# A change to a kernel

A Trainium2 kernel in raw Bass. Each change is traced through the code before it is run; then its result is given, and at the end why.

## The inputs

From the reference program:

~~~python
D_MODEL = 1024
BATCH = 1
SEQ = 512
DEPTH = 1
HEAD_DIM = 64
N_ATTN_HEADS = 8
ATTN_WIDTH = N_ATTN_HEADS * HEAD_DIM
N_CONV_GROUPS = 8
CONV_WIDTH = D_MODEL - ATTN_WIDTH
CONV_K = 3
IN_WIDTH = 3 * ATTN_WIDTH + 3 * CONV_WIDTH
DILATED_BRANCHES = ((128, 1), (512, 4), (2048, 16))
MAX_HALF = max(w // 2 for w, _ in DILATED_BRANCHES)
Q_BLOCK = 128
N_EXPERTS = 32
TOP_K = 4
D_FF = D_MODEL
SWIGLU_ALPHA = 1.702
SWIGLU_LIMIT = 7.0
EXPERT_BLOCK = 256
RMS_EPS = 1e-5
NEG_INF = -1e30
kernel_name = "hybrid_dilated_attn_shortconv_moe_encoder"
_drawn_inputs = setup_inputs
def setup_inputs(seed: int = 0) -> dict:
    key = jax.random.key(seed)
    ks = jax.random.split(key, 16)
    f32 = jnp.float32
    def gain(k, n):
        return jnp.ones((DEPTH, n), f32) + 0.02 * jax.random.normal(k, (DEPTH, n), f32)
    return {
        "x": jax.random.normal(ks[0], (BATCH, SEQ, D_MODEL), f32),
        "mix_norm_g": gain(ks[1], D_MODEL),
        "w_in": jax.random.normal(ks[2], (DEPTH, D_MODEL, IN_WIDTH), f32) * D_MODEL ** -0.5,
        "conv_w": jax.random.normal(ks[3], (DEPTH, CONV_K, CONV_WIDTH), f32) * CONV_K ** -0.5,
        "attn_out_norm_g": gain(ks[4], ATTN_WIDTH),
        "conv_out_norm_g": gain(ks[5], CONV_WIDTH),
        "w_out": jax.random.normal(ks[6], (DEPTH, D_MODEL, D_MODEL), f32) * D_MODEL ** -0.5,
        "ffn_norm_g": gain(ks[7], D_MODEL),
        "w_router": jax.random.normal(ks[8], (DEPTH, D_MODEL, N_EXPERTS), f32) * D_MODEL ** -0.5,
        "b_router": 0.01 * jax.random.normal(ks[9], (DEPTH, N_EXPERTS), f32),
        "w_gate_up": jax.random.normal(ks[10], (DEPTH, N_EXPERTS, D_MODEL, 2 * D_FF), f32) * D_MODEL ** -0.5,
        "b_gate_up": 0.01 * jax.random.normal(ks[11], (DEPTH, N_EXPERTS, 2 * D_FF), f32),
        "w_down": jax.random.normal(ks[12], (DEPTH, N_EXPERTS, D_FF, D_MODEL), f32) * D_FF ** -0.5,
        "b_down": 0.01 * jax.random.normal(ks[13], (DEPTH, N_EXPERTS, D_MODEL), f32),
        "final_norm_g": jnp.ones((D_MODEL,), f32) + 0.02 * jax.random.normal(ks[14], (D_MODEL,), f32),
    }
def setup_inputs(seed=0):
    import zlib
    import numpy as np
    out = dict(_drawn_inputs(seed))
    spreads = {}
    factors = {'b_gate_up': 8.0, 'b_down': 8.0, 'final_norm_g': 2.873}
    for name, (base, spread) in spreads.items():
        noise = np.random.default_rng([zlib.crc32(name.encode()), seed]).standard_normal(out[name].shape)
        drawn = base * np.exp(spread * noise) if base else spread * noise
        out[name] = __import__('jax').numpy.asarray(drawn.astype(out[name].dtype))
    for name, factor in factors.items():
        out[name] = (out[name] * factor).astype(out[name].dtype)
    return out
~~~

## The kernel

This version passes the check below. Parts that the changes do not touch are left out, as marked.

~~~python
from contextlib import ExitStack
import math
import concourse.bass as bass
from concourse import mybir
P = 128
F32 = mybir.dt.float32
F32R = mybir.dt.float32r
I32 = mybir.dt.int32
U32 = mybir.dt.uint32
ALU = mybir.AluOpType
ACT = mybir.ActivationFunctionType
AX = mybir.AxisListType
SEQ, D_MODEL = 512, 1024
TT = SEQ // P
KD = D_MODEL // P
HEADS, HEAD_DIM = 8, 64
# ... lines 17 to 20 left out
E, TOPK = 32, 4
# ... lines 22 to 26 left out
RAW = 12
GU_CHUNKS = D_MODEL // P
DN_CHUNKS = D_FF // (2 * P)
JOB = GU_CHUNKS + DN_CHUNKS
IN_FLIGHT = 3
BODY = 1
TURNS = BODY * JOB // RAW
FIRST = 2
TILE = 96
GROUP = 32
GROUPS = TILE // GROUP
ENGINES = 16
RUN = TILE // ENGINES
QUARTER = D_MODEL // 4
COLS = P // GROUP
ROUNDS = -(-SEQ // TILE)
PLACES = (ROUNDS + 1) * E
ROWS = TILE * PLACES
NONE = 65535
# ... lines 46 to 56 left out
def build(nc, x, mix_norm_g, w_in, conv_w, attn_out_norm_g, conv_out_norm_g, w_out, ffn_norm_g,
          w_router, b_router, w_gate_up, b_gate_up, w_down, b_down, final_norm_g, out):
    chunks = front_chunks()
    N_IN = len(chunks)
    N_FRONT = N_IN + D_MODEL // (2 * P)
    tiles_of = [TT if c[0] == "v" else 2 for c in chunks]
    first_tile = [sum(tiles_of[:i]) for i in range(N_IN + 1)]
    xn_rows = nc.dram_tensor("xn_rows", (SEQ, D_MODEL), F32, kind="Internal").ap()
    lists = nc.dram_tensor("lists", (ROWS, 2), U32, kind="Internal").ap()
    sum_rows = nc.dram_tensor("sum_rows", (SEQ, D_MODEL), F32, kind="Internal").ap()
    ctx = ExitStack()
    def sb(name, shape, dt=F32):
        return ctx.enter_context(nc.sbuf_tensor(name, shape, dt))
    def sem(name):
        return ctx.enter_context(nc.semaphore(name))
    def overlay(offset, *tensors):
        with ExitStack() as c:
            if offset:
                c.enter_context(nc.sbuf_tensor(f"before_{tensors[0][0]}", [P, offset // 4], F32))
            got = [c.enter_context(nc.sbuf_tensor(n, s, d)) for n, s, d in tensors]
        return got if len(got) > 1 else got[0]
    with ctx:
        raw01 = sb("raw01", [P, RAW_FRONT, CHUNK])
# ... lines 80 to 85 stand in the diff
        g_merge = sb("g_merge", [P, KD])
        g_ffn = sb("g_ffn", [P, KD])
        conv_c = sb("conv_c", [P, 3, NC_])
        stats = sb("stats", [P, 64])
        ss_x, std_x, rstd_x = (stats[:, TT * i:TT * i + TT] for i in range(3))
# ... lines 91 to 93 left out
        ss_s = sb("ss_s", [P, TT, KD])
        max_s = sb("max_s", [P, HEADS * TT])
        neg_max = sb("neg_max", [P, HEADS * TT])
        den = sb("den", [P, HEADS * TT])
        rden = sb("rden", [P, HEADS * TT])
        ones = sb("ones", [P, P])
        gather_list = sb("gather_list", [P, 4], U32)
# ... lines 101 to 106 stand in the diff
        K, W = 1024, 896
        merged = overlay(0, ("merged", [P, KD, SEQ], F32))
        sq_x = overlay(0, ("sq_x", [P, D_MODEL], F32))
        xnT_hi, xnT_lo = overlay(16 * K, ("xnT_hi", [P, KD, SEQ], F32R), ("xnT_lo", [P, KD, SEQ], F32R))
        qk_hi, qk_lo = overlay(48 * K, ("qk_hi", [P, 2, 2, SEQ], F32R), ("qk_lo", [P, 2, 2, SEQ], F32R))
        v_sb = overlay(64 * K, ("v_sb", [P, TT, AW], F32))
        x_sb = overlay(64 * K, ("x_sb", [P, TT, D_MODEL], F32))
        probs, pT = overlay(80 * K, ("probs", [P, TT, SEQ], F32), ("pT", [P, 2, TT, SEQ], F32))
        diff, step4, step16, seen, seen_b, seen_c = overlay(
            80 * K, ("diff", [P, W], I32), ("step4", [P, W], I32), ("step16", [P, W], I32),
            ("seen", [P, W], F32), ("seen_b", [P, W], F32), ("seen_c", [P, W], F32))
        absd, log_m, bias_h, gb_sb, gc_sb, u_sb, z_sb, sq_sb, tap = overlay(
            104 * K, ("absd", [P, W], F32), ("log_m", [P, W], F32), ("bias_h", [P, 2, W], F32),
            ("gb_sb", [P, SEQ], F32), ("gc_sb", [P, SEQ], F32), ("u_sb", [P, 2, SEQ], F32),
            ("z_sb", [P, SEQ + 2], F32), ("sq_sb", [P, 2, SEQ], F32), ("tap", [P, SEQ], F32))
        mT_hi, mT_lo = overlay(16 * K, ("mT_hi", [P, KD, SEQ], F32R), ("mT_lo", [P, KD, SEQ], F32R))
        x1 = overlay(48 * K, ("x1", [P, TT, D_MODEL], F32))
# ... lines 124 to 130 stand in the diff
         iota_e, turn_f, part_i, part_f, before, cnt_f, token, token_1) = overlay(
            92 * K, ("logits", [P, TT, E], F32), ("top_v", [P, TT, 8], F32), ("top_i", [P, TT, 8], U32),
            ("top_f", [P, TT, TOPK], F32), ("gexp", [P, TT, TOPK], F32), ("gsum", [P, 2, TT], F32),
            ("chosen", [P, TT, TOPK, E], F32), ("mask", [P, TT, E], F32), ("rank", [P, TT, E], F32),
            ("dest_f", [P, TT * TOPK], F32), ("dest", [P, TT * TOPK], U32),
            ("entry", [P, TT * TOPK, 2], U32), ("iota_e", [P, E], F32), ("turn_f", [P, TT * TOPK], F32),
            ("part_i", [P, TT * TOPK], I32), ("part_f", [P, TT * TOPK], F32),
            ("before", [P, P], F32), ("cnt_f", [P, 4], F32),
            ("token", [P, TT], F32), ("token_1", [P, TT], F32))
# ... lines 140 to 146 stand in the diff
        y_out, raw_c, raw_d = overlay(64 * K, ("y_out", [P, D_MODEL], F32), ("raw_c", [P, 2, CHUNK], F32),
                                      ("raw_d", [P, 1, CHUNK], F32))
        b_dn, b_row, b_gu, raw_a, raw_e = overlay(98 * K, ("b_dn", [P, 2 * D_FF], F32), ("b_row", [P, 2, QUARTER], F32),
                                     ("b_gu", [P, 2, QUARTER], F32), ("raw_a", [P, 2, CHUNK], F32),
                                     ("raw_e", [P, 1, CHUNK], F32))
        g_fin_row = overlay(92 * K, ("g_fin_row", [P, D_MODEL], F32))
        with ExitStack() as expert_banks:
            gu_bank = expert_banks.enter_context(nc.psum_tensor("gu_bank", [P, GROUPS, 512], F32))
        bank = [ctx.enter_context(nc.psum_tensor(f"bank{i}", [P, 512], F32)) for i in range(8)]
# ... lines 156 to 184 left out
        router_ready = sem("router_ready")
# ... lines 186 to 193 left out
        pick_1_ready, places_1_ready, list_1_ready = sem("pick_1_ready"), sem("places_1_ready"), sem("list_1_ready")
        entry_made, entry_ready = sem("entry_made"), sem("entry_ready")
        extra_ready = sem("extra_ready")
        lists_emptied, lists_ready, lists_held = sem("lists_emptied"), sem("lists_ready"), sem("lists_held")
        b_gu_loaded, b_dn_loaded = sem("b_gu_loaded"), sem("b_dn_loaded")
        b_gu_spread, b_dn_spread = sem("b_gu_spread"), sem("b_dn_spread")
        w_loaded = [sem(f"w_loaded{i}") for i in range(RAW)]
# ... lines 201 to 207 stand in the diff
        y_taken, y_ready = sem("y_taken"), sem("y_ready")
        scatter_list_loaded, y_stored = sem("scatter_list_loaded"), sem("y_stored")
        g_fin_loaded = sem("g_fin_loaded")
        sum_loaded = [sem(f"sum_loaded{t}") for t in range(TT)]
        ss_f_ready, var_f_ready, std_f_ready = sem("ss_f_ready"), sem("var_f_ready"), sem("std_f_ready")
        rstd_f_ready, out_ready, out_stored = sem("rstd_f_ready"), sem("out_ready"), sem("out_stored")
        def raw_slot(m):
            for ring in (raw01, raw_a, raw_d, raw_b, raw_e, raw_c):
                if m < ring.shape[1]:
                    return ring[:, m, :]
                m -= ring.shape[1]
        def gu_chunk(n, i):
            return i if n == 0 else n * JOB - DN_CHUNKS + i
        def dn_chunk(n, i):
            return n * JOB + 2 * GU_CHUNKS + i
# ... lines 223 to 226 left out
        assert BODY * JOB == TURNS * RAW
        def expert(j):
            return j % E if isinstance(j, int) else j & (E - 1)
        def round_(j):
            return j // E if isinstance(j, int) else j >> (E.bit_length() - 1)
        def fixed(eng, value):
            return value if isinstance(value, int) else eng.snap(eng.to_reg(value))
        def job_no(eng, n, b):
            return fixed(eng, later(n, b, BODY))
        def turns_of(eng, b):
            return [fixed(eng, later(16 * (turn + 1), b, 16 * TURNS)) for turn in range(TURNS + 2)]
# ... lines 238 to 247 left out
        def bodies(eng):
            eng.wait_ge(extra_ready, 1)
            extra = eng.value_load(extra_sb[0:1, 0:1], min_val=0, max_val=ROUNDS - 1)
            jobs = extra * E + (E - FIRST + BODY - 1)
# ... lines 252 to 259 left out
        block = ctx.enter_context(nc.Block())
        @block.sync
        def _(sp):
            for t in range(TT):
                sp.dma_start(x_sb[:, t, :], x[0, t * P:(t + 1) * P, :]).then_inc(x_loaded[t], 16)
            w_in_v = w_in[0].rearrange("(k p) n -> p k n", p=P)
            for s in range(N_FRONT):
                if s >= RAW_FRONT:
                    sp.wait_ge(front_hi, s - RAW_FRONT + 1)
                    sp.wait_ge(front_lo, s - RAW_FRONT + 1)
                slot = raw01[:, s % RAW_FRONT, :]
                for n in range(2):
                    if s < N_IN:
                        c = chunks[s][1 + n]
                        src = w_in_v[:, :, c * P:(c + 1) * P]
                        dst = slot.rearrange("p (k two n) -> p k two n", k=KD, two=2)[:, :, n, :]
                    else:
                        c = 2 * (s - N_IN) + n
                        src, dst = w_out[0, c * P:(c + 1) * P, :], slot[:, n * D_MODEL:(n + 1) * D_MODEL]
# ... lines 279 to 285 stand in the diff
                             w_down[0, e].rearrange("(p i h) n -> i p (h n)", p=P, i=DN_CHUNKS)[i])\
                  .then_inc(w_loaded[m % RAW], 16)
            def wait_slot(m, b, turns):
                used = fixed(sp, later(m - (RAW - 1), b, BODY * JOB)) if m >= RAW else 0
                if m >= RAW:
                    sp.wait_ge(w_used, used)
                    return
                if m < RAW_FRONT:
                    s = N_IN + m
                    sp.wait_ge(front_hi, s + 1)
                    sp.wait_ge(front_lo, s + 1)
                elif m == RAW_FRONT:
                    sp.wait_ge(conv_ready, NC_)
                    sp.wait_ge(sq_attn_summed, NA)
                    sp.wait_ge(sq_conv_summed, NC_)
                    sp.wait_ge(scores_taken, HEADS * TT)
                elif m == RAW_FRONT + 2:
                    sp.wait_ge(lists_emptied, 16)
                elif m == RAW_FRONT + 3:
                    wait_used(sp, N_FRONT - 1)
                elif m == RAW_FRONT + 5:
                    sp.wait_ge(ss_1_ready, TT)
                elif m == RAW_FRONT + 6:
                    sp.wait_ge(router_ready, TT)
            def job(n, b=0):
                j, turns = job_no(sp, n, b), turns_of(sp, b)
                e, before_e = fixed(sp, expert(j)), fixed(sp, expert(j - 1))
                for i in range(GU_CHUNKS):
# ... lines 314 to 327 left out
            sp.wait_ge(extra_ready, 1)
            sp.wait_ge(lists_ready, 16 * TT * TOPK)
            sp.dma_start(g_fin_row[:, :], final_norm_g.partition_broadcast(P)).then_inc(g_fin_loaded, 16)
            stored, used = (fixed(sp, later(FIRST * n, count, BODY * n)) for n in (16, JOB))
            sp.wait_ge(y_stored, stored)
            sp.wait_ge(w_used, used)
            for t in range(TT):
                sp.dma_start(raw01[:, t, 0:D_MODEL], sum_rows[t * P:(t + 1) * P, :]).then_inc(sum_loaded[t], 16)
            for t in range(TT):
                sp.wait_ge(out_ready, t + 1)
                sp.dma_start(out[0, t * P:(t + 1) * P, :], raw01[:, t, 0:D_MODEL]).then_inc(out_stored, 16)
            sp.wait_ge(out_stored, 16 * TT)
        @block.gpsimd
        def _(pool):
# ... lines 342 to 348 left out
            pool.memset(ident[:, :], 0.0).then_inc(ident_cleared, 1)
# ... lines 350 to 359 left out
            for m in range(2, len(BRANCHES) + 1):
                made(pool.tensor_scalar(seen_b[:, :], seen[:, :], float(m), math.log(m) * inv,
                                        ALU.is_equal, ALU.mult))
                pool.tensor_tensor(log_m[:, :], log_m[:, :], seen_b[:, :], ALU.add).then_inc(log_m_made, 1)
# ... lines 364 to 380 left out
            for dst, src in per_p:
                pool.dma_start(dst, src, allow_slow_non_contiguous=True).then_inc(params_loaded, 16)
            def convolve(c):
                dst = merged[:, NA + c, :]
                pool.wait_ge(proj_taken, conv_tile(CONV_DONE[c]) + 1)
                made(pool.tensor_tensor(z_sb[:, 1:SEQ + 1], gc_sb[:, :], u_sb[:, c % 2, :], ALU.mult))
                made(pool.tensor_scalar(dst, z_sb[:, 0:SEQ], conv_c[:, 0, c:c + 1], None, ALU.mult))
                for i in (1, 2):
                    made(pool.tensor_scalar(tap[:, :], z_sb[:, i:SEQ + i], conv_c[:, i, c:c + 1], None, ALU.mult))
                    made(pool.tensor_tensor(dst, dst, tap[:, :], ALU.add))
                pool.tensor_tensor(dst, dst, gb_sb[:, :], ALU.mult).then_inc(conv_ready, 1)
# ... lines 392 to 404 left out
            made(pool.memset(empty[:, :], NONE))
            pool.dma_start(lists.rearrange("(p r) c -> p (r c)", p=P), empty[:, :]).then_inc(lists_emptied, 16)
            pool.iota(iota_e[:, :], pattern=[[1, E]], base=0, channel_multiplier=0,
                      allow_small_or_imprecise_dtypes=True).then_inc(consts_made, 1)
            pool.iota(token[:, :], pattern=[[P, TT]], base=-NONE, channel_multiplier=1,
# ... lines 410 to 412 left out
                               pattern=[[1, P]], channel_multiplier=-1).then_inc(consts_made, 1)
            made(pool.memset(entry[:, :, :], 0))
            pool.iota(entry[:, :, 0].bitcast(I32), pattern=[[P, TT], [0, TOPK]], base=0, channel_multiplier=1)\
                .then_inc(entry_made, 1)
# ... lines 417 to 443 stand in the diff
                pool.wait_ge(x1_stored, 16 * TT)
                pool.wait_ge(lists_ready, 16 * TT * TOPK)
                pool.indirect_dma_start(out=sum_rows, in_=y_out[0:TILE, :], in_offset=None,
                                        out_offset=bass.IndirectOffsetOnAxis(ap=scatter_list[0:TILE, 0:1], axis=0),
                                        bounds_check=last_token, oob_is_err=False,
                                        compute_op=ALU.add).then_inc(y_stored, 16)
# ... lines 450 to 452 left out
            def take_scatter_list(j, at):
                if not (isinstance(j, int) and j == 0):
                    pool.wait_ge(y_stored, j * 16)
                take_list(scatter_list, 2, at, scatter_list_loaded)
            pool.wait_ge(x_got_cleared, 1)
            pool.wait_ge(xn_stored, 16 * TT)
            pool.wait_ge(list_1_ready, 1)
            gather_rows()
            last_place = pool.to_reg(ROWS - 1)
            pool.wait_ge(lists_emptied, 16)
            pool.wait_ge(entry_made, 1)
            pool.wait_ge(entry_ready, 1)
            for n in range(TT * TOPK):
                pool.indirect_dma_start(out=lists, out_offset=bass.IndirectOffsetOnAxis(ap=dest[:, n:n + 1], axis=0),
                                        in_=entry[:, n, :], in_offset=None, bounds_check=last_place,
# ... lines 468 to 474 stand in the diff
                if n > 1:
                    dn_loads = scatter(j - 2, lambda: fixed(pool, j * 16))
                else:
                    dn_loads = j * 16
                pool.wait_ge(b_dn_loaded, dn_loads)
                at = list_at(j - 1)
                spread_dn()
                take_scatter_list(j - 1, at)
# ... lines 483 to 487 left out
            end = fixed(pool, later(FIRST, count, BODY))
            dn_loads = fixed(pool, later(FIRST * 16, count, BODY * 16))
            at = scatter(end - 2, lambda: list_at(end - 1))
            pool.wait_ge(b_dn_loaded, dn_loads)
# ... lines 492 to 499 stand in the diff
                          allow_slow_non_contiguous=True).then_inc(g_mix_loaded, 16)
            act.wait_ge(ones_made, 1)
            act.activation(std_x[:, 0:1], ones[:, 0:1], ACT.Sqrt)
            for t in range(TT + 1):
# ... lines 504 to 524 left out
            for k in range(KD):
# ... lines 526 to 634 left out
            for t in range(TT):
                act.activation(xn[:, t, :], x1[:, t, :], ACT.Copy, scale=rstd_1[:, t:t + 1]).then_inc(xn_scaled, 1)
            act.wait_ge(gate_shift_ready, 1)
            act.activation(gexp[:, :, :], gexp[:, :, :], ACT.Exp).then_inc(gate_exp_ready, 1)
            for t in range(TT):
# ... lines 640 to 643 left out
                act.dma_start(xn_rows[t * P:(t + 1) * P, :], xn[:, t, :]).then_inc(xn_stored, 16)
            def turned(j, dst, bank_ready, ready):
                for g in range(2):
                    act.wait_ge(bank_ready, j * 2 + (g + 1))
                    act.activation(dst[:, g * TT:(g + 1) * TT, :].rearrange("p k n -> p (k n)"), bank[6 + g][:, 0:TT * TILE],
                                   ACT.Copy).then_inc(ready, 1)
# ... lines 650 to 654 left out
            def scale_y(j):
                act.wait_ge(scatter_list_loaded, j + 1)
                act.wait_ge(y_taken, j + 1)
                act.activation(y_out[0:TILE, :], y_out[0:TILE, :], ACT.Copy,
                               scale=scatter_list[0:TILE, 1:2].bitcast(F32)).then_inc(y_ready, 1)
            turned(0, xT, got_turned, xT_ready)
            sigmoid(0)
            def job(n, b=0):
                j = job_no(act, n, b)
                load_bias_gu(j)
# ... lines 665 to 673 stand in the diff
                for n in range(FIRST, FIRST + BODY):
                    job(n, b)
            end = fixed(act, later(FIRST, count, BODY))
            scale_y(end - 2)
            load_bias_dn(end - 1)
            scale_y(end - 1)
            act.activation(std_f[:, 0:1], ss_1[:, 0:1], ACT.Sqrt)
            for t in range(TT):
# ... lines 682 to 684 left out
                act.activation(y_out[:, :], raw01[:, t, 0:D_MODEL], ACT.Square, accum_out=ss_f[:, t:t + 1])\
# ... lines 686 to 689 left out
        def _(dve):
# ... lines 691 to 696 left out
            place, turned = absd[:, 0:GROUP], absd[:, GROUP:2 * GROUP]
            did(dve.memset(place[:, 0:1], 0.0))
            wide = 1
            while wide < GROUP:
                did(dve.tensor_scalar(place[:, wide:2 * wide], place[:, 0:wide], float(wide), None, ALU.add))
                wide *= 2
            did(dve.transpose(turned, place))
            dve.wait_ge(ident_cleared, 1)
            for q in range(P // GROUP):
                rows = slice(q * GROUP, (q + 1) * GROUP)
# ... lines 707 to 718 left out
            def near():
                dve.wait_ge(bits_ready, 3)
                dve.tensor_scalar(seen[:, :], absd[:, :], float(half[0]), None, ALU.is_le).then_inc(near_ready, 1)
# ... lines 722 to 724 left out
            def first_bias():
                dve.wait_ge(log_m_made, len(BRANCHES) - 1)
                dve.scalar_tensor_tensor(bias_h[:, 0, :], absd[:, :], -2.0 ** (-8.0 / HEADS) * HEAD_DIM ** 0.5,
                                         log_m[:, :], ALU.mult, ALU.add).then_inc(first_bias_ready, 1)
# ... lines 729 to 751 left out
            for k in range(KD):
                dve.wait_ge(xnT_hi_ready, k + 1)
                dve.scalar_tensor_tensor(xnT_lo[:, k, :], bank[k][:, :], g_mix[:, k:k + 1], xnT_hi[:, k, :],
                                         ALU.mult, ALU.subtract).then_inc(xnT_lo_ready, 1)
# ... lines 756 to 784 left out
            for h in range(HEADS):
# ... lines 786 to 807 left out
                for t in range(TT):
                    dve.tensor_scalar(probs[:, t, :], probs[:, t, :], rden[:, h * TT + t:h * TT + t + 1], None,
                                      ALU.mult).then_inc(probs_ready, 1)
# ... lines 811 to 820 left out
            def split_merged(k):
                dve.wait_ge(mT_hi_ready, k + 1)
                dve.scalar_tensor_tensor(mT_lo[:, k, :], merged[:, k, :], g_merge[:, k:k + 1], mT_hi[:, k, :],
                                         ALU.mult, ALU.subtract).then_inc(mT_lo_ready, 1)
# ... lines 825 to 831 left out
            dve.tensor_reduce(ss_g, bank[7][:, 0:TT * KD].rearrange("p (t g k) -> p t g k", t=TT, g=2),
                                  AX.X, ALU.add).then_inc(sums_taken, 1)
            dve.wait_ge(sums_taken, 1)
            dve.tensor_scalar(std_g, ss_g, 1.0 / AW, EPS, ALU.mult, ALU.add).then_inc(var_g_ready, 1)
# ... lines 836 to 839 left out
            for t in range(TT):
                for n in range(2):
                    dve.wait_ge(mix_ready, 2 * t + n + 1)
                    dst = x1[:, t, n * 512:(n + 1) * 512]
                    dve.scalar_tensor_tensor(dst, bank[2 * t + n][:, :], rstd_g[:, 2 * t:2 * t + 1], dst,
                                             ALU.mult, ALU.add).then_inc(mix_taken, 1)
# ... lines 846 to 849 left out
            def add_conv(t):
                for n in range(2):
# ... lines 852 to 854 left out
                    dve.scalar_tensor_tensor(dst, bank[2 * t + n][:, :], rstd_g[:, 2 * t + 1:2 * t + 2], dst,
                                             ALU.mult, ALU.add).then_inc(mix_taken, 1)
# ... lines 857 to 869 left out
            dve.tensor_scalar(std_1, ss_1, 1.0 / D_MODEL, EPS, ALU.mult, ALU.add).then_inc(var_1_ready, 1)
# ... lines 871 to 874 left out
            for t in range(TT):
                dve.wait_ge(router_ready, t + 1)
                did(dve.scalar_tensor_tensor(logits[:, t, :], bank[2 * t][:, 0:E], rstd_1[:, t:t + 1], b_r[:, :],
                                             ALU.mult, ALU.add))
                did(dve.max(top_v[:, t, :], logits[:, t, :]))
                did(dve.max_index(top_i[:, t, :], top_v[:, t, :], logits[:, t, :]))
                did(dve.tensor_copy(top_f[:, t, :], top_i[:, t, 0:TOPK]))
                did(dve.tensor_tensor(chosen[:, t, :, :], iota_e[:, :].unsqueeze(1).to_broadcast([P, TOPK, E]),
                                      top_f[:, t, :].unsqueeze(2).to_broadcast([P, TOPK, E]), ALU.is_equal))
                dve.tensor_reduce(mask[:, t, :], chosen[:, t, :, :].rearrange("p k e -> p e k"), AX.X, ALU.add)\
                   .then_inc(mask_ready, 1)
            dve.tensor_tensor(gexp[:, :, :], top_v[:, :, 0:TOPK], top_v[:, :, 0:1].to_broadcast([P, TT, TOPK]),
                              ALU.subtract).then_inc(gate_shift_ready, 1)
            def gain_xn(t):
                dve.wait_ge(xn_scaled, t + 1)
                dve.tensor_tensor(xn[:, t, :], xn[:, t, :], g_ffn_row[:, :], ALU.mult).then_inc(xn_dve_ready, 1)
# ... lines 891 to 894 left out
            did(dve.tensor_copy(rank[:, :, :], bank[1][:, 0:TT * E].rearrange("p (t e) -> p t e", t=TT)))
            dve.wait_ge(iota_n_made, 1)
            for t in range(TT):
                dve.tensor_scalar(pick[:, t, :], iota_n[:, :], rank[:, t, 0:1], mask[:, t, 0:1],
                                  ALU.is_equal, ALU.mult).then_inc(pick_ready, 1)
# ... lines 900 to 913 stand in the diff
                did(dve.scalar_tensor_tensor(turn_f[:, :], dest_f[:, :], float(r * TILE), turn_f[:, :],
                                             ALU.is_ge, ALU.add))
            did(dve.tensor_copy(part_i[:, :], dest_f[:, :]))
            did(dve.tensor_scalar(part_i[:, :], part_i[:, :], ENGINES.bit_length() - 1, None, ALU.arith_shift_right))
            did(dve.tensor_copy(part_f[:, :], part_i[:, :]))
            did(dve.scalar_tensor_tensor(dest_f[:, :], dest_f[:, :], float(RUN * PLACES),
                                         top_f[:, :, :].rearrange("p t k -> p (t k)"), ALU.mult, ALU.add))
            did(dve.scalar_tensor_tensor(dest_f[:, :], part_f[:, :], float((1 - RUN * ENGINES) * PLACES), dest_f[:, :],
                                         ALU.mult, ALU.add))
            did(dve.scalar_tensor_tensor(dest_f[:, :], turn_f[:, :], float(E - RUN * PLACES), dest_f[:, :],
                                         ALU.mult, ALU.add))
            did(dve.tensor_copy(dest[:, :], dest_f[:, :]))
            dve.wait_ge(gate_exp_ready, 1)
            did(dve.tensor_reduce(gsum[:, 0, :], gexp[:, :, :], AX.X, ALU.add))
            did(dve.reciprocal(gsum[:, 1, :], gsum[:, 0, :]))
            dve.wait_ge(entry_made, 1)
            for t in range(TT):
                ins = dve.tensor_scalar(entry[:, t * TOPK:(t + 1) * TOPK, 1].bitcast(F32), gexp[:, t, :],
                                        gsum[:, 1, t:t + 1], None, ALU.mult)
            ins.then_inc(entry_ready, 1)
            dve.wait_ge(counts_ready, 1)
            did(dve.tensor_reduce(cnt_f[:, 0:1], bank[5][:, 0:E], AX.X, ALU.max))
            did(dve.tensor_scalar(cnt_f[:, 1:2], cnt_f[:, 0:1], float(TILE), None, ALU.is_gt))
            for r in range(2, ROUNDS):
                did(dve.scalar_tensor_tensor(cnt_f[:, 1:2], cnt_f[:, 0:1], float(r * TILE), cnt_f[:, 1:2],
                                             ALU.is_gt, ALU.add))
            dve.tensor_copy(extra_sb[:, :], cnt_f[:, 1:2]).then_inc(extra_ready, 1)
            def spread_gu():
                dve.stream_shuffle(b_gu[:, :, :], b_row[:, :, :], [0] * GROUP).then_inc(b_gu_spread, 1)
            def clamp(j, used):
# ... lines 944 to 949 left out
                gate_b, lin_b = (b_gu[:, n, :].unsqueeze(1).to_broadcast([P, GROUPS, QUARTER]) for n in range(2))
                dve.tensor_tensor(gate_in[:, :, :], gu_bank[:, :, 0:QUARTER], gate_b, ALU.add)
                dve.tensor_tensor(lin_in[:, :, :], gu_bank[:, :, QUARTER:2 * QUARTER], lin_b, ALU.add)\
                   .then_inc(gu_taken, 1)
                dve.wait_ge(gu_taken, j + 1)
# ... lines 955 to 960 stand in the diff
                dve.scalar_tensor_tensor(lin_in[:, :, :], lin_in[:, :, :], 1.0, gate_in[:, :, :],
                                         ALU.add, ALU.mult)\
                   .then_inc(lin_gated, 1)
                dve.wait_ge(lin_gated, j + 1)
                dve.wait_ge(sig_ready, j + 1)
                dve.tensor_tensor(lin_in[:, :, :], lin_in[:, :, :], sig_in[:, :, :], ALU.mult).then_inc(act_ready, 1)
            def turn_act(j, used):
# ... lines 968 to 970 left out
                dve.transpose(aT[:, :, :].rearrange("p k (r t) -> p k r t", r=GROUPS),
                              lin_in[:, :, :].rearrange("p r (f k) -> p k r f", k=KD)).then_inc(aT_ready, 1)
            def take_y(j, used):
# ... lines 974 to 977 left out
                places = [(bank[4], 0), (bank[4], QUARTER), (bank[5], 0)]
                dve.tensor_tensor(y_out[0:TILE, 0:512], bank[4][0:TILE, :], b_dn[0:TILE, 0:512], ALU.add)
                dve.tensor_tensor(y_out[0:TILE, 512:768], bank[5][0:TILE, 0:QUARTER],
                                  b_dn[0:TILE, 512:768], ALU.add)
                for g, (bank_, col) in enumerate(places):
                    ins = dve.tensor_tensor(y_out[g * GROUP:(g + 1) * GROUP, 768:1024], bank_[TILE:P, col:col + QUARTER],
                                            b_dn[TILE:P, 768:1024], ALU.add)
                ins.then_inc(y_taken, 1)
# ... lines 986 to 991 stand in the diff
                j = job_no(dve, n, b)
                gu_loads = fixed(dve, j * 16 + 16)
# ... lines 994 to 1000 stand in the diff
            job(1)
            count = bodies(dve)
            with dve.Fori(0, count) as b:
                for n in range(FIRST, FIRST + BODY):
                    job(n, b)
            end = fixed(dve, later(FIRST, count, BODY))
            take_y(end - 1, later(FIRST * JOB, count, BODY * JOB))
            dve.wait_ge(g_fin_loaded, 16)
            for t in range(TT):
                dve.wait_ge(ss_f_ready, t + 1)
                dve.tensor_scalar(std_f[:, t:t + 1], ss_f[:, t:t + 1], 1.0 / D_MODEL, EPS, ALU.mult, ALU.add)\
# ... lines 1012 to 1015 left out
                row = raw01[:, t, 0:D_MODEL]
                dve.scalar_tensor_tensor(row, row, rstd_f[:, t:t + 1], g_fin_row[:, :], ALU.mult, ALU.mult)\
                   .then_inc(out_ready, 1)
        @block.tensor
        def _(pe):
# ... lines 1021 to 1024 left out
            for t in range(TT):
                if t == 0:
                    pe.wait_ge(ident_made, P // GROUP)
                pe.wait_ge(x_scaled, t + 1)
                for k in range(KD):
                    ins = pe.transpose(bank[k][:, t * P:(t + 1) * P], x_sb[:, t, k * P:(k + 1) * P], ident[:, :])
# ... lines 1031 to 1077 left out
            for h in range(HEADS):
                s = 3 + h
                rows, pair = slice(HEAD_DIM * (h % 2), HEAD_DIM * (h % 2) + HEAD_DIM), h // 2 % 2
                pe.wait_ge(proj_taken, first_tile[[0, 3, 5, 7][h // 2]] + 2)
                for t in range(TT):
# ... lines 1083 to 1086 left out
                    product(bank[2 + t % 2][:, :], qk_hi[rows, pair, 0, q], qk_lo[rows, pair, 0, q],
                            qk_hi[rows, pair, 1, :], qk_lo[rows, pair, 1, :], True, True).then_inc(scores_ready, 1)
# ... lines 1089 to 1126 left out
            for half in range(2):
# ... lines 1128 to 1130 left out
                for c in range(2):
# ... lines 1132 to 1136 left out
                    for t in range(TT):
                        for n in range(2):
# ... lines 1139 to 1147 left out
                            for i in range(2):
                                k, q, cols = 4 * half + 2 * c + i, slice(t * P, (t + 1) * P), \
                                    slice(i * D_MODEL + n * 512, i * D_MODEL + (n + 1) * 512)
# ... lines 1151 to 1164 left out
            for t in range(TT):
                pe.wait_ge(mask_ready, t + 1)
                ins = pe.matmul(bank[1][:, t * E:(t + 1) * E], before[:, :], mask[:, t, :], start=t == 0, stop=t == TT - 1)
                if t < TT - 1:
                    pe.matmul(bank[1][:, (t + 1) * E:TT * E], ones[:, :],
                              mask[:, t, :].unsqueeze(1).to_broadcast([P, TT - 1 - t, E]), start=False, stop=False)
                else:
                    ins.then_inc(rank_ready, 1)
            for t in range(TT):
                ins = pe.matmul(bank[5][:, 0:E], ones[:, :], mask[:, t, :], start=t == 0, stop=t == TT - 1)
            ins.then_inc(counts_ready, 1)
            pe.wait_ge(router_ready, TT)
            for t in range(TT):
                pe.wait_ge(pick_ready, t + 1)
                if t < 2:
                    pe.wait_ge(xn_dve_ready, t + 1)
# ... lines 1181 to 1207 stand in the diff
                first, last = i == 0, i == GU_CHUNKS - 1
                w = w.rearrange("p (two q n) -> p q two n", two=2, q=COLS)
                for r in range(GROUPS):
                    for c in range(COLS):
                        ins = pe.matmul(gu_bank[c * GROUP:(c + 1) * GROUP, r, :], xT[:, i, r * GROUP:(r + 1) * GROUP],
                                        w[:, c], start=first, stop=last)
                ins.then_inc(w_used, 1)
            def down(m, i, loads):
                pe.wait_ge(w_loaded[m % RAW], loads)
                w = raw_slot(m % RAW)
                for h in range(2):
                    k = 2 * i + h
                    first, last = k == 0, k == KD - 1
                    for r in range(GROUPS):
                        bank_, cols = bank[4 + r // 2], slice(r % 2 * QUARTER, (r % 2 + 1) * QUARTER)
                        at = h * D_MODEL + r * QUARTER
                        for c in range(GROUPS):
                            pe.matmul(bank_[c * GROUP:(c + 1) * GROUP, cols], aT[:, k, c * GROUP:(c + 1) * GROUP],
                                      w[:, at:at + QUARTER], start=first and r % 2 == 0, stop=last and r > 0)
                        at = h * D_MODEL + GROUPS * QUARTER
                        ins = pe.matmul(bank_[TILE:P, cols], aT[:, k, r * GROUP:(r + 1) * GROUP],
                                        w[:, at:at + QUARTER], start=first and r % 2 == 0, stop=last and r > 0)
                ins.then_inc(w_used, 1)
# ... lines 1231 to 1246 stand in the diff
                    m = dn_chunk(n - 1, i)
                    down(m, i, turns[m // RAW])
            job(1)
            count = bodies(pe)
            with pe.Fori(0, count) as b:
                for n in range(FIRST, FIRST + BODY):
                    job(n, b)
            end, turns = fixed(pe, later(FIRST, count, BODY)), turns_of(pe, count)
            pe.wait_ge(y_taken, end - 1)
            pe.wait_ge(aT_ready, end)
            for i in range(DN_CHUNKS):
                m = last_dn_chunk(i)
                down(m, i, turns[m // RAW])
_INS = ['x', 'mix_norm_g', 'w_in', 'conv_w', 'attn_out_norm_g', 'conv_out_norm_g', 'w_out', 'ffn_norm_g',
        'w_router', 'b_router', 'w_gate_up', 'b_gate_up', 'w_down', 'b_down', 'final_norm_g']
_OUTS = [((1, SEQ, D_MODEL), 'float32')]
# ... lines 1263 to 1279 left out
~~~

## The check

Each version is built for the chip and then run in the instruction-level simulator with its race detector on. The run must end, and the outputs must be finite and agree with the reference within bounds. A version can fail by a data race, a semaphore race, a deadlock, NaN or inf, wrong values, a read of memory that it has not written, or a refusal by the build. The simulator fills memory that was never written with NaN and refuses most reads of bytes that still belong to an earlier tile.

## Change 1, to the kernel above

~~~diff
--- before.py
+++ after.py
@@ -80,6 +80,9 @@
         with ExitStack() as front_only:
             hi01 = front_only.enter_context(nc.sbuf_tensor("hi01", [P, SPLIT_FRONT, CHUNK], F32R))
             lo01 = front_only.enter_context(nc.sbuf_tensor("lo01", [P, SPLIT_FRONT, CHUNK], F32R))
+        with ExitStack() as loop_only:
+            list_q = loop_only.enter_context(nc.sbuf_tensor("list_q", [P, GROUPS, PLACES, 2], U32))
+            rows_q = loop_only.enter_context(nc.sbuf_tensor("rows_q", [P, GROUPS, PLACES], U32))
         raw_g = sb("raw_g", [P, 2 * SPLIT_FRONT, CHUNK])
         ident = sb("ident", [P, P])
         g_mix = sb("g_mix", [P, KD])
@@ -101,6 +104,7 @@
         scatter_list = sb("scatter_list", [P, 4], U32)
         lists_sb = sb("lists_sb", [P, 2 * PLACES], U32)
         extra_sb = sb("extra_sb", [P, 1], I32)
+        quarter_of = sb("quarter_of", [P, 2])
         g_ffn_row = sb("g_ffn_row", [P, D_MODEL])
         w_r = sb("w_r", [P, KD, E])
         b_r = sb("b_r", [P, E])
@@ -124,7 +128,7 @@
         x1T = overlay(64 * K, ("x1T", [P, KD, SEQ], F32))
         xn = x1
         sq_x1 = overlay(126 * K, ("sq_x1", [P, D_MODEL], F32))
-        pick_1, chosen_p = overlay(64 * K, ("pick_1", [P, TT, TILE], F32), ("chosen_p", [P, TT, TOPK, E], F32))
+        pick_1, chosen_p = overlay(64 * K, ("pick_1", [P, TT, GROUPS, P], F32), ("chosen_p", [P, TT, TOPK, E], F32))
         pick, iota_n = overlay(28 * K, ("pick", [P, TT, TILE], F32), ("iota_n", [P, TILE], F32))
         empty = overlay(88 * K, ("empty", [P, ROWS // P * 2], U32))
         (logits, top_v, top_i, top_f, gexp, gsum, chosen, mask, rank, dest_f, dest, entry,
@@ -140,7 +144,7 @@
         raw_b = overlay(32 * K, ("raw_b", [P, 2, CHUNK], F32))
         raw_f = overlay(0, ("raw_f", [P, 2, CHUNK], F32))
         xT, aT, x_got = overlay(16 * K, ("xT", [P, KD, TILE], F32), ("aT", [P, KD, TILE], F32),
-                                ("x_got", [P, D_MODEL], F32))
+                                ("x_got", [P, GROUPS, QUARTER], F32))
         gate_in, lin_in, sig_in = overlay(
             48 * K, ("gate_in", [P, GROUPS, QUARTER], F32), ("lin_in", [P, GROUPS, QUARTER], F32),
             ("sig_in", [P, GROUPS, QUARTER], F32))
@@ -201,7 +205,8 @@
         w_used = sem("w_used")
         gather_list_loaded, x_gathered = sem("gather_list_loaded"), sem("x_gathered")
         x_got_cleared = sem("x_got_cleared")
-        got_turned, xT_ready = sem("got_turned"), sem("xT_ready")
+        got_turned, xT_ready, x_turned = sem("got_turned"), sem("xT_ready"), sem("x_turned")
+        quarters_made, rows_q_made = sem("quarters_made"), sem("rows_q_made")
         gu_taken, gate_clamped, lin_clamped = sem("gu_taken"), sem("gate_clamped"), sem("lin_clamped")
         sig_ready, lin_gated, act_ready = sem("sig_ready"), sem("lin_gated"), sem("act_ready")
         aT_ready, b_row_cleared = sem("aT_ready"), sem("b_row_cleared")
@@ -279,7 +284,7 @@
                     sp.dma_start(dst, src).then_inc(first_loaded[n] if s == 0 else front_loaded[s % RAW_FRONT], 16)
             def load_gu(e, i, m, b, turns):
                 wait_slot(m, b, turns)
-                sp.dma_start(raw_slot(m % RAW), w_gate_up[0, e, i * P:(i + 1) * P, :]).then_inc(w_loaded[m % RAW], 16)
+                sp.dma_start(raw_slot(m % RAW), w_gate_up[0, e].rearrange("(p i) n -> i p n", i=GU_CHUNKS)[i]).then_inc(w_loaded[m % RAW], 16)
             def load_dn(e, i, m, b, turns):
                 wait_slot(m, b, turns)
                 sp.dma_start(raw_slot(m % RAW),
@@ -417,27 +422,38 @@
             wait_used(pool, N_FRONT - 1)
             pool.iota(iota_n[:, :], pattern=[[1, ENGINES], [ENGINES, RUN]], base=0, channel_multiplier=0,
                       allow_small_or_imprecise_dtypes=True).then_inc(iota_n_made, 1)
-            pool.memset(x_got[:, :], 0.0).then_inc(x_got_cleared, 1)
+            pool.memset(x_got[:, :, :], 0.0).then_inc(x_got_cleared, 1)
+            pool.wait_ge(x_got_cleared, 1)
+            for c in range(COLS):
+                rows = slice(c * GROUP, (c + 1) * GROUP)
+                pool.memset(quarter_of[rows, 0:1], float(c)).then_inc(quarters_made, 1)
+                pool.wait_ge(quarters_made, 2 * c + 1)
+                pool.memset(quarter_of[rows, 1:2], float(COLS * NONE + c)).then_inc(quarters_made, 1)
+                pool.wait_ge(quarters_made, 2 * c + 2)
             for t in range(2, TT):
                 pool.wait_ge(xn_scaled, t + 1)
                 pool.tensor_tensor(xn[:, t, :], xn[:, t, :], g_ffn_row[:, :], ALU.mult).then_inc(xn_pool_ready, 1)
             last_token = pool.to_reg(SEQ - 1)
+            last_quarter = pool.to_reg(COLS * SEQ - 1)
+            xn_quarters = xn_rows.rearrange("s (c n) -> (s c) n", c=COLS)
             def list_at(j):
                 return fixed(pool, j * 2)
             def take_list(dst, words, at, done):
                 pool.tensor_copy(dst[0:TILE, 0:words], lists_sb[0:TILE, bass.ds(at, words)]).then_inc(done, 1)
             def gather(j):
-                at, taken, turned = list_at(j), fixed(pool, j - 1), fixed(pool, j * 2)
-                pool.wait_ge(x_gathered, j * 16 - 16)
-                take_list(gather_list, 1, at, gather_list_loaded)
+                at, taken, turned = fixed(pool, j), fixed(pool, j - 1), fixed(pool, j - 1)
+                pool.wait_ge(x_gathered, j * 16 * GROUPS - 16 * GROUPS)
+                pool.tensor_copy(gather_list[:, 0:GROUPS].unsqueeze(2), rows_q[:, :, bass.ds(at, 1)])\
+                    .then_inc(gather_list_loaded, 1)
                 pool.wait_ge(xn_stored, 16 * TT)
                 pool.wait_ge(gather_list_loaded, taken)
-                pool.wait_ge(got_turned, turned)
+                pool.wait_ge(x_turned, turned)
                 gather_rows()
             def gather_rows():
-                pool.indirect_dma_start(out=x_got[0:TILE, :], out_offset=None, in_=xn_rows,
-                                        in_offset=bass.IndirectOffsetOnAxis(ap=gather_list[0:TILE, 0:1], axis=0),
-                                        bounds_check=last_token, oob_is_err=False).then_inc(x_gathered, 16)
+                for r in range(GROUPS):
+                    pool.indirect_dma_start(out=x_got[:, r, :], out_offset=None, in_=xn_quarters,
+                                            in_offset=bass.IndirectOffsetOnAxis(ap=gather_list[:, r:r + 1], axis=0),
+                                            bounds_check=last_quarter, oob_is_err=False).then_inc(x_gathered, 16)
             def scatter(j, after):
                 pool.wait_ge(y_ready, fixed(pool, j + 1))
                 then = after()
@@ -468,7 +484,14 @@
                                         oob_is_err=False).then_inc(lists_ready, 16)
             pool.wait_ge(lists_ready, 16 * TT * TOPK)
             pool.dma_start(lists_sb[0:TILE, :], lists.rearrange("(s j) c -> s (j c)", s=TILE)).then_inc(lists_held, 16)
-            pool.wait_ge(lists_held, 16)
+            for c in range(COLS):
+                pool.dma_start(list_q[c * GROUP:(c + 1) * GROUP, :, :, :].rearrange("t r j w -> t r (j w)"),
+                               lists.rearrange("(r t j) w -> t r (j w)", r=GROUPS, t=GROUP)).then_inc(lists_held, 16)
+            pool.wait_ge(lists_held, 16 * (1 + COLS))
+            pool.wait_ge(quarters_made, 2 * COLS)
+            pool.tensor_scalar(rows_q[:, :, :], list_q[:, :, :, 0], float(COLS), quarter_of[:, 0:1], ALU.mult, ALU.add)\
+                .then_inc(rows_q_made, 1)
+            pool.wait_ge(rows_q_made, 1)
             def job(n, b=0):
                 j = job_no(pool, n, b)
                 gather(j + 1)
@@ -492,8 +515,9 @@
             take_scatter_list(end - 1, at)
             spread_dn()
             stored = scatter(end - 1, lambda: fixed(pool, end * 16))
+            gathered = fixed(pool, end * 16 * GROUPS)
             pool.wait_ge(y_stored, stored)
-            pool.wait_ge(x_gathered, stored)
+            pool.wait_ge(x_gathered, gathered)
         @block.scalar
         def _(act):
             act.dma_start(g_mix[:, :], mix_norm_g[0].rearrange("(k p) -> p k", p=P),
@@ -665,9 +689,7 @@
                 if n > 1:
                     scale_y(j - 2)
                     load_bias_dn(j - 1)
-                turned(j + 1, xT, got_turned, xT_ready)
                 sigmoid(j)
-            turned(1, xT, got_turned, xT_ready)
             job(1)
             count = bodies(act)
             with act.Fori(0, count) as b:
@@ -900,14 +922,17 @@
             gain_xn(1)
             dve.tensor_tensor(token_1[:, :], token[:, :], mask[:, :, 1], ALU.mult).then_inc(pick_1_ready, 1)
             for t in range(TT):
-                dve.tensor_scalar(pick_1[:, t, :], iota_n[:, :], rank[:, t, 1:2], None,
+                dve.tensor_scalar(pick_1[:, t, :, :].rearrange("p r (c t) -> p r c t", c=COLS),
+                                  iota_n[:, :].rearrange("p (r t) -> p r t", r=GROUPS).unsqueeze(2)
+                                  .to_broadcast([P, GROUPS, COLS, GROUP]), rank[:, t, 1:2], None,
                                   ALU.is_equal).then_inc(pick_1_ready, 1)
             for t in range(TT):
                 did(dve.tensor_tensor(chosen_p[:, t, :, :], chosen[:, t, :, :],
                                       rank[:, t, :].unsqueeze(1).to_broadcast([P, TOPK, E]), ALU.mult))
             dve.wait_ge(places_1_ready, 1)
-            dve.tensor_scalar(gather_list[0:TILE, 0:1], bank[4][0:TILE, 0:1], float(NONE), None, ALU.add)\
-               .then_inc(list_1_ready, 1)
+            dve.wait_ge(quarters_made, 2 * COLS)
+            dve.tensor_scalar(gather_list[:, 0:GROUPS], bank[4][:, 0:GROUPS], float(COLS), quarter_of[:, 1:2],
+                              ALU.mult, ALU.add).then_inc(list_1_ready, 1)
             did(dve.tensor_reduce(dest_f[:, :], chosen_p[:, :, :, :].rearrange("p t k e -> p (t k) e"), AX.X, ALU.add))
             did(dve.tensor_scalar(turn_f[:, :], dest_f[:, :], float(TILE), None, ALU.is_ge))
             for r in range(2, ROUNDS):
@@ -955,6 +980,10 @@
                 dve.tensor_scalar(gate_in[:, :, :], gate_in[:, :, :], LIMIT, None, ALU.min).then_inc(gate_clamped, 1)
                 dve.tensor_scalar(lin_in[:, :, :], lin_in[:, :, :], LIMIT, -LIMIT, ALU.min, ALU.max)\
                    .then_inc(lin_clamped, 1)
+            def turn_got(j, gathered):
+                dve.wait_ge(x_gathered, gathered)
+                dve.transpose(xT[:, :, :].rearrange("p k (r t) -> p k r t", r=GROUPS),
+                              x_got[:, :, :].rearrange("p r (f k) -> p k r f", k=KD)).then_inc(x_turned, 1)
             def gate(j):
                 dve.wait_ge(gate_clamped, j + 1)
                 dve.wait_ge(lin_clamped, j + 1)
@@ -986,6 +1015,7 @@
             dve.wait_ge(b_gu_loaded, 16)
             spread_gu()
             clamp(0, GU_CHUNKS)
+            turn_got(1, 16 * GROUPS)
             gate(0)
             turn_act(0, 0)
             def job(n, b=0):
@@ -994,7 +1024,9 @@
                 dve.wait_ge(b_gu_loaded, gu_loads)
                 done = fixed(dve, later(dn_chunk(n - 1, DN_CHUNKS - 1) + 1, b, BODY * JOB))
                 spread_gu()
+                gathered = fixed(dve, j * 16 * GROUPS + 16 * GROUPS)
                 clamp(j, later(gu_chunk(n, GU_CHUNKS - 1) + 1, b, BODY * JOB))
+                turn_got(j + 1, gathered)
                 gate(j)
                 turn_act(j, done)
                 take_y(j - 1, done)
@@ -1181,27 +1213,18 @@
                 else:
                     pe.wait_ge(xn_pool_ready, t - 1)
                 for k in range(KD):
-                    ins = pe.matmul(bank[6 + k // TT][:, (k % TT) * TILE:(k % TT + 1) * TILE], xn[:, t, k * P:(k + 1) * P],
+                    ins = pe.matmul(bank[6 + k // TT][:, (k % TT) * TILE:(k % TT + 1) * TILE], xn[:, t, :].rearrange("s (p k) -> s k p", k=KD)[:, k],
                                     pick[:, t, :], start=t == 0 and k % TT == 0,
                                     stop=t == TT - 1 and k % TT == TT - 1)
                     if t == TT - 1 and k % TT == TT - 1:
                         ins.then_inc(got_turned, 1)
                 if t == 1:
                     pe.wait_ge(pick_1_ready, 1 + TT)
-                    for u in range(TT):
-                        ins = pe.matmul(bank[4][0:TILE, 0:1], pick_1[:, u, :], token_1[:, u:u + 1], start=u == 0,
-                                        stop=u == TT - 1)
+                    for r in range(GROUPS):
+                        for u in range(TT):
+                            ins = pe.matmul(bank[4][:, r:r + 1], pick_1[:, u, r], token_1[:, u:u + 1],
+                                            start=r == 0 and u == 0, stop=u == TT - 1)
                     ins.then_inc(places_1_ready, 1)
-            def transpose_got(j):
-                pe.wait_ge(x_gathered, j * 16)
-                turn(x_got, got_turned)
-            def turn(src, done):
-                for g in range(2):
-                    for k in range(TT):
-                        ins = pe.transpose(bank[6 + g][:, k * TILE:(k + 1) * TILE],
-                                           src[0:TILE, (g * TT + k) * P:(g * TT + k + 1) * P],
-                                           ident[0:TILE, 0:TILE])
-                    ins.then_inc(done, 1)
             def gate_up(m, i, loads):
                 pe.wait_ge(w_loaded[m % RAW], loads)
                 w = raw_slot(m % RAW)
@@ -1231,16 +1254,14 @@
             pe.wait_ge(xT_ready, 2)
             for i in range(GU_CHUNKS):
                 gate_up(i, i, 16)
-            transpose_got(1)
             def job(n, b=0):
                 j, turns = job_no(pe, n, b), turns_of(pe, b)
                 pe.wait_ge(gu_taken, j)
-                pe.wait_ge(xT_ready, j * 2 + 2)
+                pe.wait_ge(x_turned, j)
                 for i in range(GU_CHUNKS):
                     m = gu_chunk(n, i)
                     gate_up(m, i, turns[m // RAW])
                 pe.wait_ge(aT_ready, j)
-                transpose_got(j + 1)
                 if n > 1:
                     pe.wait_ge(y_taken, j - 1)
                 for i in range(DN_CHUNKS):
~~~

### Trace

**Step 1. The hunks, in order.**
- Front memory: `list_q` [P,3,224,2] U32 and `rows_q` [P,3,224] U32 are allocated over `hi01`/`lo01`, and a permanent `quarter_of` [P,2] is added.
- Overlay at 64K: `pick_1` changes from [P,TT,96] to [P,TT,3,128], with `chosen_p` behind it.
- `x_got` becomes [P,3,256].
- Semaphores `x_turned`, `quarters_made` and `rows_q_made` are added.
- `load_gu` takes weight rows p*8+i.
- Pool: `quarter_of` memsets, three quarter-row gathers per job, four `list_q` loads, the `rows_q` computation and a new final wait.
- ACT: `turned` is gone for jobs 1 and up.
- DVE: `pick_1` and `gather_list` are written in the new shape, and `turn_got` is added.
- PE: strided `xn` columns, `places_1` as 3x4 matmuls, `transpose_got` removed, and a wait on `x_turned`.

**Step 2. Does the new feature order agree on both matmul operands?** Weight chunk i holds row p*8+i on partition p. `x_got[c*32+t, r, f*8+k]` holds feature c*256+f*8+k of token row r*32+t. A transpose in 32x32 blocks puts it at partition c*32+f, column k, position r*32+t. That partition p gives p*8+k = c*256+f*8+k. For job 0, `xn[:, t, :].rearrange("s (p k) -> s k p", k=KD)[:, k]` gives the same order. The operands agree.

**Step 3. The first list.** `pick_1[:, u, r]` is [P,128], with four copies of 32 places. `bank[4][:, r:r + 1]` gets `start` only at r=0, u=0. That clears the has_written bits of the bank in all four quadrants, so columns 1 and 2 overwrite at u=0 and then add. A filled place gives 4*(token-65535) + 4*65535 + c = 4*token+c. An empty place gives 262140+c, above the bound 2047, and is skipped. All values are below 2^24. The arithmetic holds.

**Step 4. The later lists.** PLACES = 7*32 = 224. Row s*224+j with s = r*32+t matches `"(r t j) w -> t r (j w)"`. Five DMAs make `lists_held` 80, and the wait is 16*(1+4) = 80. `rows_q` is 4*row+c, with `quarters_made` at 8 before it. The two new tensors take 5376+2688 = 8064 bytes, placed where `hi01` starts. `raw_g` shares those bytes but is absent from `raw_slot`'s rings. Front work that read `hi01` ended before `wait_used(pool, N_FRONT - 1)`; the body of that helper is left out.

**Step 5. The gather cycle.** Job 1's three gathers bring `x_gathered` to 48, and `turn_got(1, 48)` takes it. `gather(2)` waits for 48, takes its list, then waits for `x_turned` 1 before overwriting `x_got`. `turn_got(2)` waits for 96, and for a middle job j=10 `turn_got(11)` waits for 528 = 11*48. At the end `end*48` covers `gather(end)`. No count is met by a later gather, since the next one needs the turn first. No cycle appears.

**Step 6. Is `xT` overwritten while PE reads it?** `turn_got(j+1)` follows `clamp(j, ...)`, whose argument is the `w_used` count after job j's eight gate-up chunks. PE job j then waits `x_turned` >= j. The lines of `clamp` that perform the wait are left out, but the argument is passed for it. The removed ACT and PE steps used `bank[6]`, `bank[7]` and `got_turned`, and both replaced waits have successors.

**Step 7. What else owns the bytes of the larger `pick_1`?** Before, it took 4*96*4 = 1536 bytes and `chosen_p` 4*4*32*4 = 2048, ending at 64K+3584. Now `pick_1` takes 4*384*4 = 6144 bytes (64K to 70K) and `chosen_p` runs from 70K to 72K. The older tenant `x1T` (64K to 80K) is read by the router matmuls, and DVE has waited `router_ready` up to TT before the masks. That side is closed.

**Step 8. The later tenants.** `overlay(64 * K, ("y_out", [P, D_MODEL], F32), ("raw_c", [P, 2, CHUNK], F32)` puts `y_out` at 64K to 68K. CHUNK is one gate-up row, 2048 floats or 8 KiB, so `raw_c` slot 0 spans 68K to 76K. The old 3584 bytes stayed under `y_out`. The new 8192 bytes reach 4096 bytes into `raw_c` slot 0.

**Step 9. When is that slot loaded?** `wait_slot` maps m < RAW_FRONT to the four w_out chunks, so RAW_FRONT is 4. Rings: `raw01` 0-3, `raw_a` 4-5, `raw_d` 6, `raw_b` 7-8, `raw_e` 9, `raw_c` 10-11. m=10 is `gu_chunk(1, 2)` = 12-4+2. Its wait is `elif m == RAW_FRONT + 6: sp.wait_ge(router_ready, TT)`. The `w_used` wait starts only at m=12. Earlier slots wait on front work, `lists_emptied` and `ss_1_ready`, none of which follows the picks.

**Step 10. Can DVE's writes fall before that wait?** `router_ready` reaches TT before the last mask, while `pick_1` follows masks, the rank matmuls, `rank` and `pick`. Plane t=2 covers bytes 3072 to 4608, crossing 68K. Plane t=3 covers 4608 to 6144, wholly inside slot 0. PE reads them as `pick_1[:, u, r]`, and DVE then writes and reduces `chosen_p` at 70K to 72K. SP's DMA of expert 1's weights writes 68K to 76K on all partitions with only `router_ready` behind it. No printed line makes SP wait for `pick_1_ready`, `places_1_ready` or the reduction into `dest_f`. Lines 314 to 327 of SP's job are left out, and the diff changes nothing there.

**Step 11. Remaining places.** `pick_1`'s operands have three free dimensions, `quarter_of` slices start at multiples of 32, and `x_got` shrinks to 3072 bytes. PSUM reads are by DVE only. Nothing there fails earlier.

**Step 12. Weighing.** The index arithmetic and the new semaphore counts hold. The grown overlay does not: the m=10 weight DMA and the `pick_1`/`chosen_p` accesses share 68K to 72K with no order between them. Wrong routing or weights could follow, but a race detector should meet the unordered pair first. The forecast is a data race.

Verdict before the run: it fails with a data race (chance of passing: 6 in 100).

### Result

The version failed with a data race.

~~~text
RaceCondition: Single-core race (core 0)
WRITE(pick_1) without proper synchronization with prior op WRITE(raw_c) that updates w_loaded10 to 16, but this WRITE only waited on w_loaded10 >= 0. The prior op is SDMA packets on HWDGE queue of SP (qSPDynamicHW) engines 0,1,2,3,4,5,6,7,8,9,10,11,12,13,14,15 (#46 on engine 0).
Prior Instruction I-138 :  SP DMACopy wait:S[router_ready]>=4 out=[dt.float32@raw_c_set:[[4096, 128], [1, 2048]]] in=[dt.float32@in_w_gate_up_dram_set+2101248:[[16384, 128], [1, 2048]]] queue=qSPDynamicHW mode=Copy oob_is_err=True cce_op=AluOpType.bypass single_packet=False ant_dge_precooked=True  update:S[w_loaded10]+=16
Current Instruction I-1686 : DVE TensorScalarPtr out=[dt.float32@pick_1_set+768:[[1536, 128], [1, 384]]] in=[dt.float32@iota_n_set:[[96, 128], [32, 3], [0, 4], [1, 32]], dt.float32@rank_set+65:[[128, 128], [1, 1]]] op0=AluOpType.is_equal reverse0=False op1=AluOpType.bypass reverse1=False apply_transpose=False is_tensor_scalar_addr=False is_scalar_tensor_tensor=False is_tensor_tensor_scan=False negate_second_output=False  update:S[pick_1_ready]++1
~~~

## Trying a fix

Step 10 found this, using the placement of steps 8 and 9. `raw_c` is slot 10 (`w_loaded10`), I-138 is SP's load behind `router_ready` >= 4, and I-1686 is the DVE write of `pick_1` at element 768, plane 2. SP must wait for the last `chosen_p` read.

~~~diff
--- before.py
+++ after.py
@@ -312,5 +312,5 @@
                     sp.wait_ge(ss_1_ready, TT)
                 elif m == RAW_FRONT + 6:
-                    sp.wait_ge(router_ready, TT)
+                    sp.wait_ge(entry_ready, 1)
             def job(n, b=0):
                 j, turns = job_no(sp, n, b), turns_of(sp, b)
~~~

DVE raises `entry_ready` after it waits for `places_1_ready` and reduces `chosen_p`, so PE's reads of `pick_1` are covered too; `router_ready` is implied. Nothing printed on the way to `entry_ready` needs slot 10 or later, so a deadlock is unlikely. Slot 11 follows in SP's order. The remaining risk is a fault hidden behind this race, in the left-out waits of `clamp` or in the use of `raw_g`. Chance of passing: 82 in 100.

The patched version stopped with an error in the simulator.

~~~text
RuntimeError: I-3406: start=False matmul into bank4 outside an open accumulation group in that PSUM bank (none started, already stopped, or the data belongs to another group): missing start=True?
~~~

### A second try, on top of the first

The first race is gone, and a fault that it hid now shows. I-3406 is a matmul with `start=False` into `bank4` with no accumulation group open. The message names no source line, but the new loop fits. At r=0, u=0 it starts a group; at r=0, u=3 `stop=u == TT - 1` ends it; r=1, u=0 then runs with `start=False`. The old code had one column, so one stop. The change kept that stop inside the loop over r, giving one start and three stops. The repair is to keep one group open over all 12 matmuls and stop it only at r=2, u=3. A start for each r would clear the bits of the whole bank's quadrants, so one stop is simpler. `down`, the `bank[6 + k // TT]` loop and the rank loop already pair their flags.

~~~diff
--- before.py
+++ after.py
@@ -1224,5 +1224,5 @@
                         for u in range(TT):
                             ins = pe.matmul(bank[4][:, r:r + 1], pick_1[:, u, r], token_1[:, u:u + 1],
-                                            start=r == 0 and u == 0, stop=u == TT - 1)
+                                            start=r == 0 and u == 0, stop=r == GROUPS - 1 and u == TT - 1)
                     ins.then_inc(places_1_ready, 1)
             def gate_up(m, i, loads):
~~~

The group opens at the first of the 12 matmuls and closes at the last, which is also the one that raises `places_1_ready`. Columns 1 and 2 find clear bits at u=0, overwrite, and then add, so the values do not change. No semaphore count or byte moves. What remains is a fault further on, in `turn_got`, the quarter-row gathers or the memory under `list_q`, which no run has yet reached. Chance of passing: 84 in 100.

The patched version passed the check.

The run confirms that both edits together satisfy the check; it was not run on a chip. The wait closes the race but orders more than needed: slot 10's load also waits for the `dest` and gate work. The last edit moves only a stop mark; it answers the simulator's check and changes no sum. "so one stop is simpler" gives no reason against `start=u == 0`: finished columns keep their data when bits are cleared.

## Why change 1 failed

The deciding rule is that a DMA into bytes that another engine still uses must be ordered after that use, or the use after the DMA's full increment. The Trainium skill's DMA page makes the completion semaphore the ordering a kernel author has. Before the change, `pick_1` and `chosen_p` ended at 3584 bytes, inside the 4096 bytes of `y_out` and below `raw_c`, so the early load was harmless.

A chip could be harmed (not run): nothing ordered the two, so either the weights or the pick masks could be overwritten.

The second rule is the simulator's: a matmul with `start=False`, issued as this kernel issues it, needs an open group in its bank. The single column before the change met it. The Trainium skill's PSUM page gives the last mark no observable effect on the hardware, so a chip would likely have computed the same sums with the early stop (not run).

The trace in hindsight. The forecast was right about the first failure, with the right cause. Steps 8 to 10 decided it. The trace missed the fault behind it: step 3 followed the `start` flag over the three columns and called the arithmetic sound, which holds, but did not follow `stop=u == TT - 1`, which ended the group at r=0.

Two side remarks are false as written, and neither touches the forecast. Step 7 has DVE wait for `router_ready` up to TT before the masks, but the loop waits for t + 1 before mask t, so only the last mask, and the picks after it, follow TT. Step 11 says that PSUM reads are by DVE only, but `turned(0, xT, got_turned, xT_ready)` stays, and there ACT reads `bank[6]` and `bank[7]`.

Step 4 leaned on a helper whose body is left out, and step 6 on left-out wait lines in `clamp`. Step 10 noted SP's left-out job lines; the first message shows the load ahead of the `pick_1` write, with only `router_ready` as its own wait, so no left-out line ordered it after that write. The patched version keeps the gather and `turn_got` code unchanged, which supports steps 5 and 6 in the simulator only.

To carry over. When a tensor in a hand-placed overlay grows, add up its new end and its shifted neighbours' ends, list every other overlay's tenant in those bytes, and check that the accesses of any two tenants that share bytes are ordered, by DMA or by engine: the later tenant's first write must come after the earlier tenant's last use, and this holds for the shifted neighbours too. When a matmul group gains an outer loop, follow its stop flag through that loop as well as its start flag.
